# A change to a kernel

A Trainium2 kernel in raw Bass. Each change is traced through the code before it is run; then its result is given, and at the end why.

## The inputs

From the reference program:

~~~python
D_MODEL = 1024
BATCH = 1
SEQ = 256
DEPTH = 2
MIX_WIDTH = D_MODEL
HEAD_DIM = 64
DA_WIDTH = MIX_WIDTH // 2
DA_HEADS = DA_WIDTH // (2 * HEAD_DIM)
SB_WIDTH = MIX_WIDTH - DA_WIDTH
SB_HEADS = SB_WIDTH // HEAD_DIM
ROPE_DIM = HEAD_DIM // 4
ROPE_THETA = 500000.0
Q_BLOCK = 128
N_GROUPS = 4
EXPERTS_PER_GROUP = 8
N_EXPERTS = N_GROUPS * EXPERTS_PER_GROUP
TOP_K_IN_GROUP = 2
EXPERT_FF = D_MODEL // 4
RMS_EPS = 1e-6
PROJ_WIDTH = 3 * DA_WIDTH + 3 * SB_WIDTH
SPLITS = [DA_WIDTH, 2 * DA_WIDTH, 3 * DA_WIDTH, 3 * DA_WIDTH + SB_WIDTH, 3 * DA_WIDTH + 2 * SB_WIDTH]
kernel_name = 'hybrid_diffattn_stickbreak_hmoe'
_drawn_inputs = setup_inputs
def setup_inputs(seed: int = 0) -> dict:
    key = jax.random.key(seed)
    ks = jax.random.split(key, 20)
    L, D = DEPTH, D_MODEL
    f32 = jnp.float32
    def normal(k, shape, scale):
        return jax.random.normal(k, shape, f32) * scale
    def gain(k, shape):
        return 1.0 + 0.02 * jax.random.normal(k, shape, f32)
    return {
        'x': normal(ks[0], (BATCH, SEQ, D), 1.0),
        'norm1_g': gain(ks[1], (L, D)),
        'w_in': normal(ks[2], (L, D, PROJ_WIDTH), D ** -0.5),
        'q_norm_g': gain(ks[3], (L, HEAD_DIM)),
        'k_norm_g': gain(ks[4], (L, HEAD_DIM)),
        'lambda_q1': normal(ks[5], (L, HEAD_DIM), 0.1),
        'lambda_k1': normal(ks[6], (L, HEAD_DIM), 0.1),
        'lambda_q2': normal(ks[7], (L, HEAD_DIM), 0.1),
        'lambda_k2': normal(ks[8], (L, HEAD_DIM), 0.1),
        'da_out_g': gain(ks[9], (L, 2 * HEAD_DIM)),
        'sb_out_g': gain(ks[10], (L, HEAD_DIM)),
        'w_out': normal(ks[11], (L, MIX_WIDTH, D), MIX_WIDTH ** -0.5),
        'norm2_g': gain(ks[12], (L, D)),
        'w_router_group': normal(ks[13], (L, D, N_GROUPS), D ** -0.5),
        'b_router_group': normal(ks[14], (L, N_GROUPS), 0.01),
        'w_router_expert': normal(ks[15], (L, D, N_EXPERTS), D ** -0.5),
        'b_router_expert': normal(ks[16], (L, N_EXPERTS), 0.01),
        'w_gate': normal(ks[17], (L, N_EXPERTS, D, EXPERT_FF), D ** -0.5),
        'w_up': normal(ks[18], (L, N_EXPERTS, D, EXPERT_FF), D ** -0.5),
        'w_down': normal(ks[19], (L, N_EXPERTS, EXPERT_FF, D), EXPERT_FF ** -0.5),
    }
def setup_inputs(seed=0):
    import zlib
    import numpy as np
    out = dict(_drawn_inputs(seed))
    spreads = {}
    factors = {'da_out_g': 2.68,
     'b_router_group': 7.639,
     'b_router_expert': 9.212,
     'sb_out_g': 3.746,
     'norm2_g': 3.092}
    for name, (base, spread) in spreads.items():
        noise = np.random.default_rng([zlib.crc32(name.encode()), seed]).standard_normal(out[name].shape)
        drawn = base * np.exp(spread * noise) if base else spread * noise
        out[name] = jnp.asarray(drawn.astype(out[name].dtype))
    for name, factor in factors.items():
        out[name] = (out[name] * factor).astype(out[name].dtype)
    return out
~~~

## The kernel

This version passes the check below. Parts that the changes do not touch are left out, as marked.

~~~python
import math
from contextlib import ExitStack
import concourse.bass as bass
import numpy as np
from concourse import mybir
F32 = mybir.dt.float32
I32 = mybir.dt.int32
ALU = mybir.AluOpType
ACT = mybir.ActivationFunctionType
AX = mybir.AxisListType
P = 128
D = 1024
SEQ = 256
DEPTH = 2
TT = SEQ // P
KC = D // P
HD = 64
PAIRS = 4
HALF = D // 2
GROUPS, PER_GROUP, EXPERTS = 4, 8, 32
FF = D // 4
FC = FF // P
LANES = 4
SLOTS = P // LANES
ROUNDS = SEQ // SLOTS
SETS = EXPERTS // LANES
ROPE = HD // 8
ROPE_THETA = 500000.0
EPS = 1e-6
SCALE = HD ** -0.5
NEG = -1e30
BIG = 64.0
DA_Q, DA_K, DA_V, SB_Q, SB_K, SB_V = range(6)
ORDER = [DA_Q, DA_K, SB_Q, SB_K, DA_V, SB_V]
BLOCKS = len(ORDER) + 2
SLOTS_W = 6
SIDE = SLOTS_W
UNITS = BLOCKS + EXPERTS
def block_slot(l, i):
    a, b = ((0, 1), (4, 5)) if l % 2 == 0 else ((4, 5), (0, 1))
    return (a + b + (2, 3) + a)[i]
def lane_slot(l, g, j):
    if j < 2:
        return block_slot(l, 2 + j - 2 * (g % 2))
    return SIDE if j == 2 and g % 2 else j
SB_ORDER = [4, 5, 0, 1, 2, 3]
PROJ_BANK = [(4, 5), (6, 7), (4, 5), (6, 7), (4, 5), (4, 5)]
QKT_BANK = [(0, 1), (2, 3), (2, 3), (0, 1)]
DAS_BANK = [(0, 1), (2, 3), (0, 1)]
DAT_BANK = [6, 7, 6]
SB_BANK = [0, 1, 6, 7, 2, 3]
DAO_BANK = [2, 3]
SBO_BANK = [4, 5]
OT_BANK = [(0, 1), (6, 7)]
OP_BANK = [(2, 4), (3, 5)]
SC_BANK = [(6, 7), (4, 5)]
C_ID, C_GE, C_LT, C_ONE, C_MQ, C_MS, C_IOTA, C_REV, C_OFF, C_COS, C_SIN, C_END = np.cumsum(
# ... lines 58 to 76 left out
def decoder(nc, const, x, norm1_g, w_in, q_norm_g, k_norm_g, lambda_q1, lambda_k1, lambda_q2, lambda_k2,
            da_out_g, sb_out_g, w_out, norm2_g, w_router_group, b_router_group, w_router_expert,
            b_router_expert, w_gate, w_up, w_down, out):
    with ExitStack() as ctx:
        def sb(name, shape, dt=F32):
            return ctx.enter_context(nc.sbuf_tensor(name, shape, dt))
        def sem(name):
            return ctx.enter_context(nc.semaphore(name))
        wbuf = sb("wbuf", [P, SLOTS_W + 1, KC * HALF])
        dnbuf = sb("dnbuf", [P, LANES, FC * D])
        x_sb = sb("x_sb", [P, TT, D])
        xn = sb("xn", [P, TT, D])
        hTbuf = sb("hTbuf", [P, KC * SEQ])
        qkT = sb("qkT", [P, 4 * PAIRS * SEQ])
        cst = sb("cst", [P, C_END])
        g1 = sb("g1", [P, D])
        g2 = sb("g2", [P, D])
        wr = sb("wr", [P, KC, GROUPS + EXPERTS])
        br = sb("br", [P, GROUPS + EXPERTS])
        qkg = sb("qkg", [P, 2, HD])
        dag = sb("dag", [P, 2 * HD])
        sbg = sb("sbg", [P, HD])
        lamv = sb("lamv", [P, 4, HD])
        lams = sb("lams", [P, 4])
        ssq = sb("ssq", [P, TT])
        rstd = sb("rstd", [P, TT])
# ... lines 103 to 122 left out
        ident = cst[:, C_ID:C_GE]
# ... lines 124 to 126 left out
        def over(ap, n):
            return ap.unsqueeze(1).broadcast_to([P, n, ap.shape[1]])
        hT = hTbuf[:, :].rearrange("p (k t) -> p k t", k=KC)
# ... lines 130 to 141 left out
        def take(n):
            at[0] += n
            return qkT[:, at[0] - n:at[0]]
# ... lines 145 to 155 left out
        ps = [ctx.enter_context(nc.psum_tensor(f"bank{i}", [P, HALF], F32)) for i in range(8)]
        ident_in, const_in = sem("ident_in"), sem("const_in")
        x_in = [sem(f"x_in{t}") for t in range(TT)]
        g1_in = [sem(f"g1_in{l}") for l in range(DEPTH)]
        par_in = [sem(f"par_in{l}") for l in range(DEPTH)]
        block_in = [sem(f"block_in{i}") for i in range(BLOCKS)]
        block0_rest_in = sem("block0_rest_in")
        gu_in = [[sem(f"gu_in{p}{j}") for j in range(LANES)] for p in range(2)]
        dn_in = [sem(f"dn_in{j}") for j in range(LANES)]
        out_done = sem("out_done")
        norm_r, h_ready = sem("norm_r"), sem("h_ready")
        hT_ps, hT_d, hT_a = sem("hT_ps"), sem("hT_d"), sem("hT_a")
        proj_ps, proj_out, slot_used = sem("proj_ps"), sem("proj_out"), sem("slot_used")
        qk_ss, qk_r, qk_normed = sem("qk_ss"), sem("qk_r"), sem("qk_normed")
        qkT_ps, qkT_d, qkT_a = sem("qkT_ps"), sem("qkT_d"), sem("qkT_a")
        lam_dot, lam_exp = sem("lam_dot"), sem("lam_exp")
        da_ps, da_max, da_exp, da_mix = sem("da_ps"), sem("da_max"), sem("da_exp"), sem("da_mix")
# ... lines 173 to 177 left out
        oproj_ps, x_attn = sem("oproj_ps"), sem("x_attn")
        lg_ps, rt_diff, rt_exp, rt_asg = sem("lg_ps"), sem("rt_diff"), sem("rt_exp"), sem("rt_asg")
        pos_ps, routed = sem("pos_ps"), sem("routed")
        STEPS = ["sel_ready", "selw_ready", "gathered", "selwT_ps", "hg_d", "hg_a", "selwT_out", "gu_ps", "gate_exp",
# ... lines 182 to 184 left out
        x_moe, x_more, x_done = sem("x_moe"), sem("x_more"), sem("x_done")
        dn_used = sem("dn_used")
        PE_MORE = [more[n] for n in ("gathered", "selwT_ps", "gu_ps", "actT_ps", "dn0_ps", "dn1_ps", "sc0_ps", "sc1_ps")]
        ACT_MORE = [more[n] for n in ("hg_a", "gate_exp", "y_a")]
        DVE_MORE = [more[n] for n in ("sel_ready", "selw_ready", "hg_d", "selwT_out", "act_out", "actT_out", "y_d")] + [x_more]
        def bcast(v, n):
            return v.unsqueeze(0).broadcast_to([P, n])
        def params(l):
            yield qkg[:, 0, :], bcast(q_norm_g[l], HD)
            yield qkg[:, 1, :], bcast(k_norm_g[l], HD)
            for n, v in enumerate((lambda_q1, lambda_k1, lambda_q2, lambda_k2)):
                yield lamv[:, n, :], bcast(v[l], HD)
            yield dag[:, :], bcast(da_out_g[l], 2 * HD)
            yield sbg[:, :], bcast(sb_out_g[l], HD)
            yield g2[:, :], bcast(norm2_g[l], D)
            yield wr[:, :, 0:GROUPS], w_router_group[l].rearrange("(p k) n -> p k n", k=KC)
            yield wr[:, :, GROUPS:], w_router_expert[l].rearrange("(p k) n -> p k n", k=KC)
            yield br[:, 0:GROUPS], bcast(b_router_group[l], GROUPS)
            yield br[:, GROUPS:], bcast(b_router_expert[l], EXPERTS)
        N_PAR = 13 * 16
        w_gate_e = w_gate.rearrange("l e (p k) f -> (l e) p (k f)", k=KC)
        w_up_e = w_up.rearrange("l e (p k) f -> (l e) p (k f)", k=KC)
        w_down_e = w_down.rearrange("l e (p c) d -> (l e) p (c d)", c=FC)
        MORE = ROUNDS - 1
        GATHERS = SETS + 1
        def second_round_early(eng, n_set, most, early):
            with eng.If(most > SLOTS):
                early(eng.snap(n_set * MORE + 1))
# ... lines 213 to 234 left out
        def _(sp_):
            def load_block(l, i):
                free = l * UNITS + (-LANES, -LANES, 0, 0, 0, 0, 1, 2)[i]
                if free > 0:
                    sp_.wait_ge(slot_used, free)
                w, c = (w_in, ORDER[i] * HALF) if i < len(ORDER) else (w_out, (i - len(ORDER)) * HALF)
                dst = wbuf[:, block_slot(l, i), :].rearrange("p (k c) -> p k c", k=KC)
                src = w[l, :, c:c + HALF].rearrange("(k p) c -> p k c", p=P)
                if i == 0:
                    sp_.dma_start(dst[:, 0:KC // 2, :], src[:, 0:KC // 2, :]).then_inc(block_in[0], 16)
                    sp_.dma_start(dst[:, KC // 2:, :], src[:, KC // 2:, :]).then_inc(block0_rest_in, 16)
                else:
                    sp_.dma_start(dst, src).then_inc(block_in[i], 16)
            def load_gu(l, g, parity, j):
                e = g * LANES + (l * EXPERTS + j)
                for h, w in enumerate((w_gate_e, w_up_e)):
                    sp_.dma_start(wbuf[:, lane_slot(l, parity, j), h * KC * FF:(h + 1) * KC * FF], w[e])\
                       .then_inc(gu_in[parity][j], 16)
            def load_set(l, g, parity, lanes=(0, 1, 2)):
                sp_.wait_ge(slot_used, g * LANES + (l * UNITS + BLOCKS - LANES))
                for j in lanes:
                    load_gu(l, g, parity, j)
                sp_.wait_ge(slot_used, g * LANES + (l * UNITS + BLOCKS))
                load_gu(l, g, parity, 3)
                sp_.wait_ge(dn_used, g + l * SETS)
                for j in range(LANES):
                    load_dn(l, g, j)
            def load_dn(l, g, j):
                sp_.dma_start(dnbuf[:, j, :], w_down_e[g * LANES + (l * EXPERTS + j)]).then_inc(dn_in[j], 16)
            sp_.dma_start(x_sb[:, 0, :], x[0, 0:P, :]).then_inc(x_in[0], 16)
            sp_.dma_start(g1[:, :], bcast(norm1_g[0], D)).then_inc(g1_in[0], 16)
            sp_.dma_start(ident, const[:, C_ID:C_GE]).then_inc(ident_in, 16)
            sp_.dma_start(x_sb[:, 1, :], x[0, P:2 * P, :]).then_inc(x_in[1], 16)
            for l in range(DEPTH):
                for i in range(BLOCKS):
                    load_block(l, i)
                    if l == 0 and i == 0:
                        sp_.dma_start(cst[:, C_GE:], const[:, C_GE:]).then_inc(const_in, 16)
                        for dst, src in params(0):
                            sp_.dma_start(dst, src).then_inc(par_in[0], 16)
                for j in range(LANES):
                    sp_.wait_ge(slot_used, l * UNITS + 3 + j)
                    load_gu(l, 0, 0, j)
                sp_.wait_ge(o_ready, (l + 1) * TT)
                for j in range(LANES):
                    load_dn(l, 0, j)
                load_gu(l, 1, 1, 2)
                load_set(l, 1, 1, (0, 1))
                with sp_.Fori(1, SETS // 2) as h:
                    load_set(l, sp_.snap(h * 2), 0)
                    load_set(l, sp_.snap(h * 2 + 1), 1)
            sp_.wait_ge(x_done, DEPTH)
            sp_.dma_start(out[0].rearrange("(t p) d -> p t d", p=P), x_sb[:, :, :]).then_inc(out_done, 16)
            sp_.wait_ge(out_done, 16)
        @block.gpsimd
        def _(pool):
            for l in range(1, DEPTH):
                pool.wait_ge(routed, l)
                nc.gpsimd.dma_start(g1[:, :], bcast(norm1_g[l], D)).then_inc(g1_in[l], 16)
                for dst, src in params(l):
                    nc.gpsimd.dma_start(dst, src).then_inc(par_in[l], 16)
        @block.scalar
        def _(act):
            act.preload_act_table_set("natural_log_exp_and_others")
            def scales(out_ap, in_ap, width):
                nc.scalar.activation(out_ap, in_ap, ACT.Ln, bias=EPS, scale=1.0 / width)
                act.drain()
                return nc.scalar.activation(out_ap, out_ap, ACT.Exp, scale=-0.5)
            def norm(l, t):
                nc.scalar.activation(y, x_sb[:, t, :], ACT.Square, accum_out=ssq[:, t:t + 1])
                act.drain()
                scales(rstd[:, t:t + 1], ssq[:, t:t + 1], D).then_inc(norm_r, 1)
            def hT_half(n, t):
                act.wait_ge(hT_ps, n * 2 * TT + 2 * t + 2)
                nc.scalar.copy(hT[:, 4:8, t * P:(t + 1) * P],
                               ps[2 * t + 1][:, :].rearrange("p (k c) -> p k c", k=4)).then_inc(hT_a, 1)
            def proj_tile(l, i, t):
                act.wait_ge(proj_ps, l * 12 + 2 * i + t + 1)
                if i in (2, 3):
                    act.wait_ge(qkT_ps, l * 8 + 2 * (i - 2) + 2)
                dst = stage[:, i % 2, t, :] if i < 4 else v_sb[:, t, i - 4, :]
                nc.scalar.activation(dst, ps[PROJ_BANK[i][t]][:, :], ACT.Copy, scale=rstd[:, t:t + 1]).then_inc(proj_out, 1)
            def proj(l, i):
                for t in range(TT):
                    proj_tile(l, i, t)
            def qk_scale(l, i):
                act.wait_ge(qk_ss, l * 2 + i + 1)
                scales(hr[:, i * 16:i * 16 + 16], hss[:, i * 16:i * 16 + 16], HD).then_inc(qk_r, 1)
            def qkT_half(l, i):
                act.wait_ge(qkT_ps, l * 8 + 2 * i + 2)
                nc.scalar.copy(qk[:, i, :, P:2 * P], ps[QKT_BANK[i][1]][:, :].rearrange("p (a c) -> p a c", a=PAIRS))\
                  .then_inc(qkT_a, 1)
            def softmax_exp(l, u):
                act.wait_ge(da_max, l * 3 + u + 1)
                keys = P if u == 0 else 2 * P
                heads = HALF // keys
                for e in range(2):
                    for h in range(heads):
                        c = e * heads + h
                        s = s_da[:, u, e, h * keys:(h + 1) * keys]
                        last = nc.scalar.activation(s, s, ACT.Exp, bias=dmax[:, u, c:c + 1],
                                                    accum_out=dsum[:, u, c:c + 1])
                act.drain().then_inc(da_exp, 1)
            def softplus_ln(l, ws):
                for w in ws:
                    n = SB_ORDER.index(w)
                    act.wait_ge(sb_abs, l * 6 + n + 1)
                    nc.scalar.activation(sp[w], sp[w], ACT.Exp)
                act.drain()
                for w in ws:
                    nc.scalar.activation(sp[w], sp[w], ACT.Ln, bias=1.0).then_inc(sb_ln, 1)
            def daT_copy(l, u):
                act.wait_ge(daT_ps, l * 3 + u + 1)
                nc.scalar.copy(aT[u], ps[DAT_BANK[u]][:, :].rearrange("p (b c) -> p b c", b=4)).then_inc(daT_out, 1)
            def break_exp(l, w):
                act.wait_ge(sb_arg, l * 6 + SB_ORDER.index(w) + 1)
                nc.scalar.activation(zm[:, w, :], zm[:, w, :], ACT.Exp).then_inc(sb_a, 1)
            def gather_copy(s, n, dst):
                act.wait_ge(s["gathered"], n)
                nc.scalar.copy(dst[:, 4:8, :], ps[1][:, :].rearrange("p (k s) -> p k s", k=4)).then_inc(s["hg_a"], 1)
            def gate(s, n):
                act.wait_ge(s["gu_ps"], n)
                nc.scalar.activation(eg, ps[2][:, 0:FF], ACT.Exp, scale=-1.0).then_inc(s["gate_exp"], 1)
            def y_copy(s, n):
                act.wait_ge(s["dn1_ps"], n)
                nc.scalar.copy(y[:, HALF:], ps[5][:, :]).then_inc(s["y_a"], 1)
            def early(n):
                gather_copy(more, n, hgT_more)
                gate(more, n)
            def late(n):
                y_copy(more, n)
            def whole(n, r):
                early(n)
                late(n)
            for l in range(DEPTH):
                if l == 0:
                    act.wait_ge(x_in[0], 16)
                else:
                    act.wait_ge(x_done, l)
                norm(l, 0)
                hT_half(2 * l, 0)
                if l == 0:
                    act.wait_ge(x_in[1], 16)
                norm(l, 1)
                hT_half(2 * l, 1)
                act.wait_ge(lam_dot, l + 1)
                nc.scalar.activation(lams[:, 2:4], lams[:, 0:2], ACT.Exp).then_inc(lam_exp, 1)
                proj(l, 0)
                qk_scale(l, 0)
                proj(l, 1)
                qk_scale(l, 1)
# ... lines 386 to 410 left out
                for t in range(TT):
                    act.wait_ge(o_ps, l * TT + t + 1)
                    nc.scalar.activation(osq[:, 2 * t, :], ps[DAO_BANK[t]][:, :], ACT.Square)
                    nc.scalar.activation(osq[:, 2 * t + 1, :], ps[SBO_BANK[t]][:, :], ACT.Square)
                    act.drain().then_inc(o_sq, 1)
                    act.wait_ge(o_ss, l * TT + t + 1)
                    scales(oss[:, t, 12:16], oss[:, t, 0:4], 2 * HD)
                    scales(oss[:, t, 16:24], oss[:, t, 4:12], HD)
                    act.drain().then_inc(o_r, 1)
                for t in range(TT):
                    act.wait_ge(oT_ps, l * 4 + 2 * t + 2)
                    nc.scalar.copy(hT[:, 4:8, t * P:(t + 1) * P],
                                   ps[OT_BANK[t][1]][:, :].rearrange("p (k c) -> p k c", k=4)).then_inc(oT_a, 1)
                for t in range(TT):
                    act.wait_ge(x_attn, l * 2 * TT + 2 * (t + 1))
                    norm(l, t)
                    hT_half(2 * l + 1, t)
                act.wait_ge(rt_diff, 2 * l + 1)
                nc.scalar.activation(r4[:, 1], r4[:, 0], ACT.Exp).then_inc(rt_exp, 1)
                act.wait_ge(rt_diff, 2 * l + 2)
                nc.scalar.activation(rs[:, 5, :], rs[:, 4, :], ACT.Exp).then_inc(rt_exp, 1)
                act.wait_ge(routed, l + 1)
                gather_copy(first, l * GATHERS + 1, hgT)
# ... lines 434 to 438 left out
                    y_copy(first, act.snap(g + l * SETS + 1))
                    further_rounds(act, g + l * SETS, most, late, whole, ACT_MORE)
        @block.vector
        def _(dve):
            V = nc.vector
            gap = dve.drain
            def hT_half(n, t):
                dve.wait_ge(hT_ps, n * 2 * TT + 2 * t + 1)
                V.tensor_copy(hT[:, 0:4, t * P:(t + 1) * P],
                              ps[2 * t][:, :].rearrange("p (k c) -> p k c", k=4)).then_inc(hT_d, 1)
            def qk_norm(l, i):
                b = stage[:, i, :, :]
                rows = b.rearrange("p t c -> p (t c)")
                heads = rows.rearrange("p (h c) -> p h c", c=HD)
                dve.wait_ge(proj_out, l * 12 + 2 * i + 2)
                V.tensor_tensor(sq, rows, rows, ALU.mult)
                gap()
                V.tensor_reduce(hss[:, i * 16:i * 16 + 16], sq.rearrange("p (h c) -> p h c", c=HD),
                                AX.X, ALU.add).then_inc(qk_ss, 1)
                dve.wait_ge(qk_r, l * 2 + i + 1)
                V.tensor_tensor(heads, heads, hr[:, i * 16:i * 16 + 16].unsqueeze(2).broadcast_to([P, 16, HD]), ALU.mult)
                gap()
                V.tensor_tensor(heads, heads, over(qkg[:, i, :], 16), ALU.mult)
                gap()
                for t in range(TT):
                    h = b[:, t, :].rearrange("p (h c) -> p h c", c=HD)
                    first, second = h[:, :, 0:ROPE], h[:, :, ROPE:2 * ROPE]
                    cos = over(cst[:, C_COS + t * ROPE:C_COS + (t + 1) * ROPE], 8)
                    sin = over(cst[:, C_SIN + t * ROPE:C_SIN + (t + 1) * ROPE], 8)
                    part = [rope[:, n, t * 8 * ROPE:(t + 1) * 8 * ROPE].rearrange("p (h c) -> p h c", c=ROPE) for n in range(4)]
                    V.tensor_tensor(part[0], first, cos, ALU.mult)
                    V.tensor_tensor(part[1], second, sin, ALU.mult)
                    V.tensor_tensor(part[2], second, cos, ALU.mult)
                    V.tensor_tensor(part[3], first, sin, ALU.mult)
                gap()
                for t in range(TT):
                    h = b[:, t, :].rearrange("p (h c) -> p h c", c=HD)
                    part = [rope[:, n, t * 8 * ROPE:(t + 1) * 8 * ROPE].rearrange("p (h c) -> p h c", c=ROPE) for n in range(4)]
                    V.tensor_tensor(h[:, :, 0:ROPE], part[0], part[1], ALU.subtract)
                    last = V.tensor_tensor(h[:, :, ROPE:2 * ROPE], part[2], part[3], ALU.add)
                gap().then_inc(qk_normed, 1)
            def qkT_half(l, i):
                dve.wait_ge(qkT_ps, l * 8 + 2 * i + 1)
                V.tensor_copy(qk[:, i, :, 0:P], ps[QKT_BANK[i][0]][:, :].rearrange("p (a c) -> p a c", a=PAIRS))\
                 .then_inc(qkT_d, 1)
# ... lines 484 to 512 left out
            def sb_scores(l, ws):
                for w in ws:
                    heads = 4 if w >= 4 else 2
                    mask = cst[:, C_MS:C_MS + (P if w >= 4 else 2 * P)]
                    dve.wait_ge(sb_ps, l * 6 + SB_ORDER.index(w) + 1)
                    V.scalar_tensor_tensor(zm[:, w, :].rearrange("p (h c) -> p h c", h=heads),
                                           ps[SB_BANK[w]][:, :].rearrange("p (h c) -> p h c", h=heads),
                                           SCALE, over(mask, heads), ALU.mult, ALU.add)
                gap()
                for w in ws:
                    V.scalar_tensor_tensor(sp[w], zm[:, w, :], -1.0, zm[:, w, :], ALU.mult, ALU.min).then_inc(sb_abs, 1)
            def sb_softplus(l, ws):
                for w in ws:
                    dve.wait_ge(sb_ln, l * 6 + SB_ORDER.index(w) + 1)
                    V.scalar_tensor_tensor(sp[w], zm[:, w, :], 0.0, sp[w], ALU.max, ALU.add).then_inc(sb_sp, 1)
            def sb_argument(l, w):
                dve.wait_ge(sb_cum, l * 6 + SB_ORDER.index(w) + 1)
                V.tensor_tensor(zm[:, w, :], zm[:, w, :], ps[SB_BANK[w]][:, :], ALU.subtract).then_inc(sb_arg, 1)
            def first_of(onehot, values, top, weights):
                V.tensor_tensor(onehot, values, top.unsqueeze(2).broadcast_to(list(values.shape)), ALU.is_equal)
                gap()
                V.tensor_tensor(onehot, onehot, over(weights, TT), ALU.mult)
                gap()
                V.tensor_reduce(rs[:, 7, :], onehot, AX.X, ALU.max)
                gap()
                V.tensor_tensor(onehot, onehot, rs[:, 7, :].unsqueeze(2).broadcast_to(list(values.shape)), ALU.is_equal)
                gap()
# ... lines 540 to 562 left out
            def gather_copy(s, n, dst, dst_w, bank):
                dve.wait_ge(s["gathered"], n)
                V.tensor_copy(dst[:, 0:4, :], ps[0][:, :].rearrange("p (k s) -> p k s", k=4)).then_inc(s["hg_d"], 1)
                dve.wait_ge(s["selwT_ps"], n)
                V.tensor_copy(dst_w.rearrange("p t s -> p (t s)"), ps[bank][:, 0:TT * P]).then_inc(s["selwT_out"], 1)
            def activate(s, n):
                dve.wait_ge(s["gate_exp"], n)
                V.tensor_scalar(rg, eg, 1.0, None, ALU.add)
                gap()
                V.reciprocal(rg, rg)
                gap()
                V.tensor_tensor(tg, ps[2][:, 0:FF], rg, ALU.mult)
                gap()
                V.tensor_tensor(act_sb.rearrange("p (c f) -> p f c", c=FC),
                                ps[2][:, FF:2 * FF].rearrange("p (f c) -> p f c", c=FC),
                                tg.rearrange("p (f c) -> p f c", c=FC), ALU.mult).then_inc(s["act_out"], 1)
            def act_copy(s, n):
                dve.wait_ge(s["actT_ps"], n)
                V.tensor_copy(actT.rearrange("p c s -> p (c s)"), ps[3][:, 0:FF]).then_inc(s["actT_out"], 1)
            def into_x(s, n, done):
                dve.wait_ge(s["dn0_ps"], n)
                V.tensor_copy(y[:, 0:HALF], ps[4][:, :]).then_inc(s["y_d"], 1)
                for t in range(TT):
                    dve.wait_ge(s[f"sc{t}_ps"], n)
                    for h in range(2):
                        c = slice(h * HALF, (h + 1) * HALF)
                        V.tensor_tensor(x_sb[:, t, c], x_sb[:, t, c], ps[SC_BANK[t][h]][:, :], ALU.add)
                gap().then_inc(done, 1)
# ... lines 591 to 598 left out
                def early(m, r=1):
                    select(more, g, r)
                    gather_copy(more, m, hgT_more, selwT_more, 7)
                    activate(more, m)
                def late(m):
                    act_copy(more, m)
                    into_x(more, m, x_more)
                def whole(m, r):
                    early(m, r)
                    late(m)
# ... lines 609 to 613 left out
            V.memset(pos[:, :, EXPERTS:], -1.0)
            V.memset(wgt[:, :, EXPERTS:], 0.0)
            for l in range(DEPTH):
                lam_init = 0.8 - 0.6 * math.exp(-0.3 * l)
                dve.wait_ge(g1_in[l], 16)
                for t in range(TT):
                    if l == 0:
                        dve.wait_ge(x_in[t], 16)
                    V.tensor_tensor(xn[:, t, :], x_sb[:, t, :], g1[:, :], ALU.mult).then_inc(h_ready, 1)
                for t in range(TT):
                    hT_half(2 * l, t)
                if l == 0:
                    dve.wait_ge(const_in, 16)
                dve.wait_ge(par_in[l], N_PAR)
                prod = sq[:, 0:2 * HD].rearrange("p (n c) -> p n c", n=2)
                V.tensor_tensor(prod, lamv[:, 0:4:2, :], lamv[:, 1:4:2, :], ALU.mult)
                gap()
# ... lines 631 to 674 left out
                for t in range(TT):
                    for h in range(2):
                        dve.wait_ge(oproj_ps, l * 4 + 2 * t + h + 1)
                        c = slice(h * HALF, (h + 1) * HALF)
                        V.tensor_tensor(x_sb[:, t, c], x_sb[:, t, c], ps[OP_BANK[t][h]][:, :], ALU.add).then_inc(x_attn, 1)
                        if t == 1 and h == 0:
                            hT_half(2 * l + 1, 0)
                    gap()
                    V.tensor_tensor(xn[:, t, :].rearrange("p (k c) -> p c k", k=KC),
                                    x_sb[:, t, :].rearrange("p (c k) -> p c k", k=KC),
                                    g2[:, :].rearrange("p (c k) -> p c k", k=KC), ALU.mult).then_inc(h_ready, 1)
                hT_half(2 * l + 1, 1)
                dve.wait_ge(hT_ps, (2 * l + 2) * 2 * TT)
                for t in range(TT):
                    dve.wait_ge(norm_r, 4 * l + 2 + t + 1)
                    V.tensor_scalar(xn[:, t, :], xn[:, t, :], rstd[:, t:t + 1], None, ALU.mult)
                dve.wait_ge(lg_ps, l + 1)
                for t in range(TT):
                    V.scalar_tensor_tensor(lg[:, t, :], ps[4][:, t * 64:t * 64 + GROUPS + EXPERTS], rstd[:, t:t + 1],
                                           br[:, :], ALU.mult, ALU.add)
                gap()
                gl, el = lg[:, :, 0:GROUPS], lg[:, :, GROUPS:]
                V.tensor_reduce(rs[:, 0, :], gl, AX.X, ALU.max)
                gap()
                V.tensor_tensor(r4[:, 0], gl, rs[:, 0, :].unsqueeze(2).broadcast_to([P, TT, GROUPS]), ALU.subtract).then_inc(rt_diff, 1)
                first_of(r4[:, 2], gl, rs[:, 0, :], cst[:, C_REV:C_REV + GROUPS])
                V.tensor_scalar(r4[:, 3], r4[:, 2], -NEG, NEG, ALU.mult, ALU.add)
# ... lines 702 to 744 left out
                with dve.Fori(0, SETS // 2) as pair:
                    for parity in range(2):
                        expert_set(l, dve.snap(pair * 2 + parity), parity)
                gap().then_inc(x_done, 1)
        @block.tensor
        def _(pe):
            MM, TR = nc.tensor.matmul, nc.tensor.transpose
            def transpose_x(n, t):
                pe.wait_ge(h_ready, n * TT + t + 1)
                for k in range(KC):
                    last = TR(ps[2 * t + k // 4][:, (k % 4) * P:(k % 4 + 1) * P], xn[:, t, k * P:(k + 1) * P], ident)
                    if k % 4 == 3:
                        last.then_inc(hT_ps, 1)
            def block_of(l, i):
                return wbuf[:, block_slot(l, i), :].rearrange("p (k c) -> p k c", k=KC)
            def proj_tile(l, i, t):
                if t == 0:
                    pe.wait_ge(block_in[i], (l + 1) * 16)
                if i == 0:
                    pe.wait_ge(hT_d, 2 * l * TT + t + 1)
                    pe.wait_ge(hT_a, 2 * l * TT + t + 1)
                if i >= 2:
                    before = i - 1 if i == 5 else i - 2
                    pe.wait_ge(proj_out, l * 12 + 2 * before + t + 1)
                w = block_of(l, i)
                for k in range(KC):
                    if i == 0 and k == KC // 2:
                        pe.wait_ge(block0_rest_in, (l + 1) * 16)
                    last = MM(ps[PROJ_BANK[i][t]][:, :], hT[:, k, t * P:(t + 1) * P], w[:, k, :],
                              start=(k == 0), stop=(k == KC - 1))
                last.then_inc(proj_ps, 1)
                if t == TT - 1:
                    pe.drain().then_inc(slot_used, 1)
            def proj(l, i):
                for t in range(TT):
                    proj_tile(l, i, t)
            def transpose_qk(l, i):
                if i < 2:
                    pe.wait_ge(qk_normed, l * 2 + i + 1)
                else:
                    pe.wait_ge(proj_out, l * 12 + 2 * i + 2)
                if i == 0:
                    pe.wait_ge(hT_a, 2 * l * TT + TT)
                    pe.wait_ge(hT_d, 2 * l * TT + TT)
                if i >= 2:
                    pe.wait_ge(da_max, l * 3 + i)
                for t in range(TT):
                    for a in range(PAIRS):
                        last = TR(ps[QKT_BANK[i][t]][:, a * P:(a + 1) * P], stage[:, i % 2, t, a * P:(a + 1) * P], ident)
                    last.then_inc(qkT_ps, 1)
            def da_scores(l, u):
                keys = P if u == 0 else 2 * P
                heads = HALF // keys
                q0 = 0 if u == 0 else P
                a0 = 2 if u == 2 else 0
                for h in range(heads):
                    for e in range(2):
                        rows = slice(e * HD, (e + 1) * HD)
                        last = MM(ps[DAS_BANK[u][e]][:, h * keys:(h + 1) * keys], qk[rows, 0, a0 + h, q0:q0 + P],
                                  qk[rows, 1, a0 + h, 0:keys], start=True, stop=True)
                pe.drain().then_inc(da_ps, 1)
# ... lines 806 to 816 left out
            def da_transpose(l, u):
                pe.wait_ge(da_mix, l * 3 + u + 1)
                for b in range(4):
                    last = TR(ps[DAT_BANK[u]][:, b * P:(b + 1) * P], s_da[:, u, 0, b * P:(b + 1) * P], ident)
                last.then_inc(daT_ps, 1)
            def cumulate(l, w):
                pe.wait_ge(sb_sp, l * 6 + SB_ORDER.index(w) + 1)
                MM(ps[SB_BANK[w]][:, :], tri_ge, sp[w], start=True, stop=(w >= 4))
                if w < 4:
                    MM(ps[SB_BANK[w]][:, :].rearrange("p (h q) -> p h q", h=2)[:, :, P:], ones,
                       sp[4 + w % 2][:, (w // 2) * 2 * P:(w // 2 + 1) * 2 * P].rearrange("p (h q) -> p h q", h=2),
                       start=False, stop=True)
                pe.drain().then_inc(sb_cum, 1)
            def router(l, t):
                pe.wait_ge(hT_d, (2 * l + 1) * TT + t + 1)
                pe.wait_ge(hT_a, (2 * l + 1) * TT + t + 1)
                for k in range(KC):
                    last = MM(ps[4][:, t * 64:t * 64 + GROUPS + EXPERTS], hT[:, k, t * P:(t + 1) * P], wr[:, k, :],
                              start=(k == 0), stop=(k == KC - 1))
                if t == TT - 1:
                    last.then_inc(lg_ps, 1)
            def ranks(l):
                pe.wait_ge(rt_asg, 2 * l + 1)
                MM(ps[5][:, 0:TT * EXPERTS], tri_lt, asg[:, 0:TT, :], start=True, stop=False)
                MM(ps[5][:, EXPERTS:2 * EXPERTS], ones, asg[:, 0, :], start=False, stop=True)
                pe.wait_ge(rt_asg, 2 * l + 2)
                MM(ps[5][:, 2 * EXPERTS:3 * EXPERTS], ones, asg[:, TT, :], start=True, stop=True).then_inc(pos_ps, 1)
            def gather(s, n):
                pe.wait_ge(s["sel_ready"], n)
                for k in range(KC):
                    for t in range(TT):
                        last = MM(ps[k // 4][:, (k % 4) * P:(k % 4 + 1) * P], xn[:, t, k * P:(k + 1) * P], sel[:, t, :],
                                  start=(t == 0), stop=(t == TT - 1))
                last.then_inc(s["gathered"], 1)
            def transpose_weights(s, n, bank):
                pe.wait_ge(s["selw_ready"], n)
                for t in range(TT):
                    last = TR(ps[bank][:, t * P:(t + 1) * P], selw[:, t, :], ident)
                last.then_inc(s["selwT_ps"], 1)
            def gate_up(s, n, src, slots):
                pe.wait_ge(s["hg_d"], n)
                pe.wait_ge(s["hg_a"], n)
                for k in range(KC):
                    for j in range(LANES):
                        w = wbuf[:, slots[j], :].rearrange("p (a k f) -> p a k f", a=2, k=KC)
                        MM(ps[2][j * SLOTS:(j + 1) * SLOTS, :].rearrange("p (a f) -> p a f", a=2),
                           src[:, k, j * SLOTS:(j + 1) * SLOTS], w[:, :, k, :], start=(k == 0), stop=(k == KC - 1))
                pe.drain().then_inc(s["gu_ps"], 1)
            def transpose_act(s, n):
                pe.wait_ge(s["act_out"], n)
                for c in range(FC):
                    last = TR(ps[3][:, c * P:(c + 1) * P], act_sb[:, c * P:(c + 1) * P], ident)
                last.then_inc(s["actT_ps"], 1)
                pe.wait_ge(s["actT_out"], n)
            def down(s):
                for h in range(2):
                    for c in range(FC):
                        for j in range(LANES):
                            MM(ps[4 + h][j * SLOTS:(j + 1) * SLOTS, :], actT[:, c, j * SLOTS:(j + 1) * SLOTS],
                               dnbuf[:, j, c * D + h * HALF:c * D + (h + 1) * HALF], start=(c == 0), stop=(c == FC - 1))
                    pe.drain().then_inc(s[f"dn{h}_ps"], 1)
            def scatter(s, n, weights):
                pe.wait_ge(s["y_d"], n)
                pe.wait_ge(s["y_a"], n)
                for t in range(TT):
                    for h in range(2):
                        last = MM(ps[SC_BANK[t][h]][:, :], weights[:, t, :], y[:, h * HALF:(h + 1) * HALF], start=True, stop=True)
                    last.then_inc(s[f"sc{t}_ps"], 1)
# ... lines 885 to 899 left out
                def early(m):
                    pe.wait_ge(first["hg_d"], g + (l * GATHERS + 2))
                    pe.wait_ge(first["hg_a"], g + (l * GATHERS + 2))
                    gather(more, m)
                    transpose_weights(more, m, 7)
                    gate_up(more, m, hgT_more, slots)
                    pe.wait_ge(more["selwT_out"], m)
                    with pe.If(most <= 2 * SLOTS):
                        pe.sem_inc(slot_used, LANES)
                def late(m):
                    transpose_act(more, m)
                    pe.wait_ge(x_moe, g + (l * SETS + 2))
                    down(more)
                    with pe.If(most <= 2 * SLOTS):
                        pe.sem_inc(dn_used, 1)
                    pe.wait_ge(more["selwT_out"], m)
                    scatter(more, m, selwT_more)
                def whole(m, r):
                    pe.wait_ge(x_more, m)
                    gather(more, m)
                    transpose_weights(more, m, 7)
                    gate_up(more, m, hgT_more, slots)
                    transpose_act(more, m)
                    down(more)
                    pe.wait_ge(more["selwT_out"], m)
                    scatter(more, m, selwT_more)
# ... lines 926 to 931 left out
                pe.wait_ge(first["selwT_out"], g + (l * GATHERS + 2))
                scatter(first, n, selwT2[parity])
                further_rounds(pe, g + l * SETS, most, late, whole, PE_MORE)
                with pe.If(most > 2 * SLOTS):
                    pe.sem_inc(slot_used, LANES)
                    pe.sem_inc(dn_used, 1)
            pe.wait_ge(ident_in, 16)
            for l in range(DEPTH):
                for t in range(TT):
                    transpose_x(2 * l, t)
                proj(l, 0)
                proj(l, 1)
                transpose_qk(l, 0)
                proj(l, 2)
                transpose_qk(l, 1)
                pe.wait_ge(qkT_d, l * 4 + 2)
# ... lines 948 to 980 left out
                for t in range(TT):
# ... lines 982 to 988 left out
                    for hh in range(2 * PAIRS):
# ... lines 990 to 994 left out
                        if t == 1:
                            MM(ps[SBO_BANK[t]][:, cols], zm[:, 4 + e, a * P:(a + 1) * P], v_sb[:, 1, 1, cols],
                               start=False, stop=True)
                    pe.drain().then_inc(o_ps, 1)
                for t in range(TT):
                    pe.wait_ge(o_ready, l * TT + t + 1)
                    for k in range(KC):
                        last = TR(ps[OT_BANK[t][k // 4]][:, (k % 4) * P:(k % 4 + 1) * P], xn[:, t, k * P:(k + 1) * P], ident)
                        if k % 4 == 3:
                            last.then_inc(oT_ps, 1)
                    pe.wait_ge(oT_d, l * TT + t + 1)
                    pe.wait_ge(oT_a, l * TT + t + 1)
                    for h in range(2):
                        if t == 1 and h == 1:
                            transpose_x(2 * l + 1, 0)
                        i = len(ORDER) + h
                        pe.wait_ge(block_in[i], (l + 1) * 16)
                        w = block_of(l, i)
                        for k in range(KC):
                            last = MM(ps[OP_BANK[t][h]][:, :], hT[:, k, t * P:(t + 1) * P], w[:, k, :],
                                      start=(k == 0), stop=(k == KC - 1))
                        last.then_inc(oproj_ps, 1)
                        if t == 1:
                            pe.drain().then_inc(slot_used, 1)
                router(l, 0)
                transpose_x(2 * l + 1, 1)
                router(l, 1)
                ranks(l)
                pe.wait_ge(routed, l + 1)
                gather(first, l * GATHERS + 1)
                transpose_weights(first, l * GATHERS + 1, 6)
                pe.wait_ge(first["selwT_out"], l * GATHERS + 1)
# ... lines 1027 to 1029 left out
NAMES = ["x", "norm1_g", "w_in", "q_norm_g", "k_norm_g", "lambda_q1", "lambda_k1", "lambda_q2", "lambda_k2",
         "da_out_g", "sb_out_g", "w_out", "norm2_g", "w_router_group", "b_router_group", "w_router_expert",
         "b_router_expert", "w_gate", "w_up", "w_down"]
def kernel(**inputs):
    import concourse.bacc as bacc
    from concourse.bass_utils import run_bass_kernel_spmd
    nc = bacc.Bacc("TRN2", target_bir_lowering=False, num_devices=1)
    arrays = {"in_const": shape_constants()}
    arrays |= {f"in_{n}": np.ascontiguousarray(inputs[n]) for n in NAMES}
    aps = [nc.dram_tensor(n, a.shape, mybir.dt.from_np(a.dtype), kind="ExternalInput").ap() for n, a in arrays.items()]
    out = nc.dram_tensor("out_0", (1, SEQ, D), F32, kind="ExternalOutput").ap()
    decoder(nc, *aps, out)
    return run_bass_kernel_spmd(nc, [arrays], core_ids=[0]).results[0]["out_0"]
~~~

## The check

Each version is built for the chip and then run in the instruction-level simulator with its race detector on. The run must end, and the outputs must be finite and agree with the reference within bounds. A version can fail by a data race, a semaphore race, a deadlock, NaN or inf, wrong values, a read of memory that it has not written, or a refusal by the build. The simulator fills memory that was never written with NaN and refuses most reads of bytes that still belong to an earlier tile.

## Change 1, to the kernel above

~~~diff
--- before.py
+++ after.py
@@ -89,7 +89,8 @@
         hTbuf = sb("hTbuf", [P, KC * SEQ])
         qkT = sb("qkT", [P, 4 * PAIRS * SEQ])
         cst = sb("cst", [P, C_END])
-        g1 = sb("g1", [P, D])
+        g1T = sb("g1T", [P, KC])
+        g2T = sb("g2T", [P, KC])
         g2 = sb("g2", [P, D])
         wr = sb("wr", [P, KC, GROUPS + EXPERTS])
         br = sb("br", [P, GROUPS + EXPERTS])
@@ -163,7 +164,7 @@
         gu_in = [[sem(f"gu_in{p}{j}") for j in range(LANES)] for p in range(2)]
         dn_in = [sem(f"dn_in{j}") for j in range(LANES)]
         out_done = sem("out_done")
-        norm_r, h_ready = sem("norm_r"), sem("h_ready")
+        norm_r = sem("norm_r")
         hT_ps, hT_d, hT_a = sem("hT_ps"), sem("hT_d"), sem("hT_a")
         proj_ps, proj_out, slot_used = sem("proj_ps"), sem("proj_out"), sem("slot_used")
         qk_ss, qk_r, qk_normed = sem("qk_ss"), sem("qk_r"), sem("qk_normed")
@@ -189,6 +190,8 @@
         DVE_MORE = [more[n] for n in ("sel_ready", "selw_ready", "hg_d", "selwT_out", "act_out", "actT_out", "y_d")] + [x_more]
         def bcast(v, n):
             return v.unsqueeze(0).broadcast_to([P, n])
+        def gain1(l):
+            return norm1_g[l].rearrange("(p k) -> p k", k=KC)
         def params(l):
             yield qkg[:, 0, :], bcast(q_norm_g[l], HD)
             yield qkg[:, 1, :], bcast(k_norm_g[l], HD)
@@ -197,11 +200,12 @@
             yield dag[:, :], bcast(da_out_g[l], 2 * HD)
             yield sbg[:, :], bcast(sb_out_g[l], HD)
             yield g2[:, :], bcast(norm2_g[l], D)
+            yield g2T[:, :], norm2_g[l].rearrange("(p k) -> p k", k=KC)
             yield wr[:, :, 0:GROUPS], w_router_group[l].rearrange("(p k) n -> p k n", k=KC)
             yield wr[:, :, GROUPS:], w_router_expert[l].rearrange("(p k) n -> p k n", k=KC)
             yield br[:, 0:GROUPS], bcast(b_router_group[l], GROUPS)
             yield br[:, GROUPS:], bcast(b_router_expert[l], EXPERTS)
-        N_PAR = 13 * 16
+        N_PAR = 14 * 16
         w_gate_e = w_gate.rearrange("l e (p k) f -> (l e) p (k f)", k=KC)
         w_up_e = w_up.rearrange("l e (p k) f -> (l e) p (k f)", k=KC)
         w_down_e = w_down.rearrange("l e (p c) d -> (l e) p (c d)", c=FC)
@@ -239,7 +243,7 @@
                     sp_.wait_ge(slot_used, free)
                 w, c = (w_in, ORDER[i] * HALF) if i < len(ORDER) else (w_out, (i - len(ORDER)) * HALF)
                 dst = wbuf[:, block_slot(l, i), :].rearrange("p (k c) -> p k c", k=KC)
-                src = w[l, :, c:c + HALF].rearrange("(k p) c -> p k c", p=P)
+                src = w[l, :, c:c + HALF].rearrange("(p k) c -> p k c" if i < len(ORDER) else "(k p) c -> p k c", p=P)
                 if i == 0:
                     sp_.dma_start(dst[:, 0:KC // 2, :], src[:, 0:KC // 2, :]).then_inc(block_in[0], 16)
                     sp_.dma_start(dst[:, KC // 2:, :], src[:, KC // 2:, :]).then_inc(block0_rest_in, 16)
@@ -262,8 +266,8 @@
             def load_dn(l, g, j):
                 sp_.dma_start(dnbuf[:, j, :], w_down_e[g * LANES + (l * EXPERTS + j)]).then_inc(dn_in[j], 16)
             sp_.dma_start(x_sb[:, 0, :], x[0, 0:P, :]).then_inc(x_in[0], 16)
-            sp_.dma_start(g1[:, :], bcast(norm1_g[0], D)).then_inc(g1_in[0], 16)
             sp_.dma_start(ident, const[:, C_ID:C_GE]).then_inc(ident_in, 16)
+            sp_.dma_start(g1T[:, :], gain1(0)).then_inc(g1_in[0], 16)
             sp_.dma_start(x_sb[:, 1, :], x[0, P:2 * P, :]).then_inc(x_in[1], 16)
             for l in range(DEPTH):
                 for i in range(BLOCKS):
@@ -290,7 +294,7 @@
         def _(pool):
             for l in range(1, DEPTH):
                 pool.wait_ge(routed, l)
-                nc.gpsimd.dma_start(g1[:, :], bcast(norm1_g[l], D)).then_inc(g1_in[l], 16)
+                nc.gpsimd.dma_start(g1T[:, :], gain1(l)).then_inc(g1_in[l], 16)
                 for dst, src in params(l):
                     nc.gpsimd.dma_start(dst, src).then_inc(par_in[l], 16)
         @block.scalar
@@ -303,11 +307,14 @@
             def norm(l, t):
                 nc.scalar.activation(y, x_sb[:, t, :], ACT.Square, accum_out=ssq[:, t:t + 1])
                 act.drain()
-                scales(rstd[:, t:t + 1], ssq[:, t:t + 1], D).then_inc(norm_r, 1)
-            def hT_half(n, t):
+                scales(rstd[:, t:t + 1], ssq[:, t:t + 1], D)
+                act.drain().then_inc(norm_r, 1)
+            def hT_half(n, t, gain):
                 act.wait_ge(hT_ps, n * 2 * TT + 2 * t + 2)
-                nc.scalar.copy(hT[:, 4:8, t * P:(t + 1) * P],
-                               ps[2 * t + 1][:, :].rearrange("p (k c) -> p k c", k=4)).then_inc(hT_a, 1)
+                for k in range(4):
+                    last = nc.scalar.activation(hT[:, 4 + k, t * P:(t + 1) * P], ps[2 * t + 1][:, k * P:(k + 1) * P],
+                                                ACT.Copy, scale=gain[:, 4 + k:5 + k])
+                last.then_inc(hT_a, 1)
             def proj_tile(l, i, t):
                 act.wait_ge(proj_ps, l * 12 + 2 * i + t + 1)
                 if i in (2, 3):
@@ -367,16 +374,15 @@
                 early(n)
                 late(n)
             for l in range(DEPTH):
-                if l == 0:
-                    act.wait_ge(x_in[0], 16)
-                else:
-                    act.wait_ge(x_done, l)
-                norm(l, 0)
-                hT_half(2 * l, 0)
-                if l == 0:
-                    act.wait_ge(x_in[1], 16)
-                norm(l, 1)
-                hT_half(2 * l, 1)
+                act.wait_ge(g1_in[l], 16)
+                for t in range(TT):
+                    hT_half(2 * l, t, g1T)
+                for t in range(TT):
+                    if l == 0:
+                        act.wait_ge(x_in[t], 16)
+                    else:
+                        act.wait_ge(x_done, l)
+                    norm(l, t)
                 act.wait_ge(lam_dot, l + 1)
                 nc.scalar.activation(lams[:, 2:4], lams[:, 0:2], ACT.Exp).then_inc(lam_exp, 1)
                 proj(l, 0)
@@ -421,10 +427,11 @@
                     act.wait_ge(oT_ps, l * 4 + 2 * t + 2)
                     nc.scalar.copy(hT[:, 4:8, t * P:(t + 1) * P],
                                    ps[OT_BANK[t][1]][:, :].rearrange("p (k c) -> p k c", k=4)).then_inc(oT_a, 1)
+                act.wait_ge(par_in[l], N_PAR)
                 for t in range(TT):
                     act.wait_ge(x_attn, l * 2 * TT + 2 * (t + 1))
+                    hT_half(2 * l + 1, t, g2T)
                     norm(l, t)
-                    hT_half(2 * l + 1, t)
                 act.wait_ge(rt_diff, 2 * l + 1)
                 nc.scalar.activation(r4[:, 1], r4[:, 0], ACT.Exp).then_inc(rt_exp, 1)
                 act.wait_ge(rt_diff, 2 * l + 2)
@@ -442,10 +449,10 @@
         def _(dve):
             V = nc.vector
             gap = dve.drain
-            def hT_half(n, t):
+            def hT_half(n, t, gain):
                 dve.wait_ge(hT_ps, n * 2 * TT + 2 * t + 1)
-                V.tensor_copy(hT[:, 0:4, t * P:(t + 1) * P],
-                              ps[2 * t][:, :].rearrange("p (k c) -> p k c", k=4)).then_inc(hT_d, 1)
+                V.tensor_tensor(hT[:, 0:4, t * P:(t + 1) * P], ps[2 * t][:, :].rearrange("p (k c) -> p k c", k=4),
+                                gain[:, 0:4].unsqueeze(2).broadcast_to([P, 4, P]), ALU.mult).then_inc(hT_d, 1)
             def qk_norm(l, i):
                 b = stage[:, i, :, :]
                 rows = b.rearrange("p t c -> p (t c)")
@@ -617,11 +624,7 @@
                 lam_init = 0.8 - 0.6 * math.exp(-0.3 * l)
                 dve.wait_ge(g1_in[l], 16)
                 for t in range(TT):
-                    if l == 0:
-                        dve.wait_ge(x_in[t], 16)
-                    V.tensor_tensor(xn[:, t, :], x_sb[:, t, :], g1[:, :], ALU.mult).then_inc(h_ready, 1)
-                for t in range(TT):
-                    hT_half(2 * l, t)
+                    hT_half(2 * l, t, g1T)
                 if l == 0:
                     dve.wait_ge(const_in, 16)
                 dve.wait_ge(par_in[l], N_PAR)
@@ -678,16 +681,13 @@
                         c = slice(h * HALF, (h + 1) * HALF)
                         V.tensor_tensor(x_sb[:, t, c], x_sb[:, t, c], ps[OP_BANK[t][h]][:, :], ALU.add).then_inc(x_attn, 1)
                         if t == 1 and h == 0:
-                            hT_half(2 * l + 1, 0)
-                    gap()
-                    V.tensor_tensor(xn[:, t, :].rearrange("p (k c) -> p c k", k=KC),
-                                    x_sb[:, t, :].rearrange("p (c k) -> p c k", k=KC),
-                                    g2[:, :].rearrange("p (c k) -> p c k", k=KC), ALU.mult).then_inc(h_ready, 1)
-                hT_half(2 * l + 1, 1)
-                dve.wait_ge(hT_ps, (2 * l + 2) * 2 * TT)
+                            hT_half(2 * l + 1, 0, g2T)
+                hT_half(2 * l + 1, 1, g2T)
                 for t in range(TT):
                     dve.wait_ge(norm_r, 4 * l + 2 + t + 1)
-                    V.tensor_scalar(xn[:, t, :], xn[:, t, :], rstd[:, t:t + 1], None, ALU.mult)
+                    V.scalar_tensor_tensor(xn[:, t, :].rearrange("p (k c) -> p c k", k=KC),
+                                           x_sb[:, t, :].rearrange("p (c k) -> p c k", k=KC), rstd[:, t:t + 1],
+                                           g2[:, :].rearrange("p (c k) -> p c k", k=KC), ALU.mult, ALU.mult)
                 dve.wait_ge(lg_ps, l + 1)
                 for t in range(TT):
                     V.scalar_tensor_tensor(lg[:, t, :], ps[4][:, t * 64:t * 64 + GROUPS + EXPERTS], rstd[:, t:t + 1],
@@ -749,10 +749,9 @@
         @block.tensor
         def _(pe):
             MM, TR = nc.tensor.matmul, nc.tensor.transpose
-            def transpose_x(n, t):
-                pe.wait_ge(h_ready, n * TT + t + 1)
+            def transpose_x(t):
                 for k in range(KC):
-                    last = TR(ps[2 * t + k // 4][:, (k % 4) * P:(k % 4 + 1) * P], xn[:, t, k * P:(k + 1) * P], ident)
+                    last = TR(ps[2 * t + k // 4][:, (k % 4) * P:(k % 4 + 1) * P], x_chunked[:, t, k, :], ident)
                     if k % 4 == 3:
                         last.then_inc(hT_ps, 1)
             def block_of(l, i):
@@ -935,10 +934,15 @@
                 with pe.If(most > 2 * SLOTS):
                     pe.sem_inc(slot_used, LANES)
                     pe.sem_inc(dn_used, 1)
+            x_chunked = x_sb[:, :, :].rearrange("p t (c k) -> p t k c", k=KC)
             pe.wait_ge(ident_in, 16)
             for l in range(DEPTH):
-                for t in range(TT):
-                    transpose_x(2 * l, t)
+                if l > 0:
+                    pe.wait_ge(x_done, l)
+                for t in range(TT):
+                    if l == 0:
+                        pe.wait_ge(x_in[t], 16)
+                    transpose_x(t)
                 proj(l, 0)
                 proj(l, 1)
                 transpose_qk(l, 0)
@@ -1006,7 +1010,8 @@
                     pe.wait_ge(oT_a, l * TT + t + 1)
                     for h in range(2):
                         if t == 1 and h == 1:
-                            transpose_x(2 * l + 1, 0)
+                            pe.wait_ge(x_attn, l * 2 * TT + 2)
+                            transpose_x(0)
                         i = len(ORDER) + h
                         pe.wait_ge(block_in[i], (l + 1) * 16)
                         w = block_of(l, i)
@@ -1017,7 +1022,8 @@
                         if t == 1:
                             pe.drain().then_inc(slot_used, 1)
                 router(l, 0)
-                transpose_x(2 * l + 1, 1)
+                pe.wait_ge(x_attn, l * 2 * TT + 4)
+                transpose_x(1)
                 router(l, 1)
                 ranks(l)
                 pe.wait_ge(routed, l + 1)
~~~

### Trace

**1. The hunks in order.**
- Buffers: `g1` [P,1024] goes; `g1T`, `g2T` [P,8] come.
- Semaphores: `h_ready` goes.
- `gain1`; `params` gains a `g2T` yield; `N_PAR` = 14*16.
- `load_block`: the w_in source becomes `(p k) c`; w_out stays `(k p) c`.
- SP and Pool load `g1T` in place of `g1`.
- ACT `norm`: drain carries `norm_r`. ACT `hT_half`: four activations with a [P,1] scale from banks 1 and 3. Layer start: both hT halves, then both norms. FFN part: `par_in` wait, hT half before norm.
- DVE `hT_half`: multiply by `gain[:, 0:4]`. Both xn products with a gain go, as does the wait `(2 * l + 2) * 2 * TT`; one `scalar_tensor_tensor` writes xn after `norm_r`.
- PE: `transpose_x(t)` reads `x_chunked`; waits on `x_done`, `x_in`, `x_attn`.

**2. Layout for the projections.** `x_chunked` is `p t (c k) -> p t k c`, so chunk k, column c is feature 8c+k. After transposing, hT[p,k] holds feature 8p+k. The w_in source `(p k) c` puts row 8p+k at [p,k], and `gain1` gives g1T[p,k] = norm1_g[8p+k]. For k=7, p=127 all three give 1023. Block 0's two halves slice k as 0:4 and 4:8 on both sides. w_out multiplies the transposed attention output, read from xn in natural chunks `k * P:(k + 1) * P`, so `(k p)` is still right there. All consistent.

**3. Layout for router and experts.** wr is `(p k) n`, and g2T uses the same order. xn is written as `p (k c) -> p c k` from x_sb `p (c k) -> p c k`: xn[k*128+c] = x[8c+k]*rstd*g2[8c+k]. That is the former value with two factors in another order, so only rounding changes. Router logits still get rstd in `V.scalar_tensor_tensor(lg[...], ..., rstd, br)`, and hT still carries no rstd. No value is doubled or lost.

**4. Parameter count.** 2 qkg + 4 lamv + dag + sbg + g2 + g2T + 2 wr + 2 br = 14, matching 14*16 = 224. DVE reads g1T after `g1_in[l]`, ACT likewise; ACT reads g2T after `par_in[l]`, DVE waited for it near the layer start. Every new buffer has a writer before its first read.

**5. Does layer 1's load overwrite g1T or g2T while they are read?** Pool waits `routed`. Layer 0 reads by ACT end in `hT_a` 3 and 4, which `router` waits for before `lg_ps`, which DVE waits for before routing. DVE's own reads come before that on its queue, and PE awaited `hT_d` too. Both are ordered.

**6. Layer start, PE.** l=0: `ident_in` 16, then `x_in[t]` 16 before each tile. l=1: `x_done` 1, after the DVE drain that ends all `into_x` work. Banks 0 to 3 were last used by the experts: DVE reads precede `x_done`. ACT's printed `y_copy` follows its gather and gate on one queue, PE waits `y_a` in `scatter`, and the final sets reach `x_done` through `sc_ps`. Part of `expert_set` is left out, but the old `h_ready` was issued by DVE after the same drain, so `x_done` carries the same order. hT is overwritten only after `hT_ps`, which PE raises after every earlier matmul; the Trainium skill's TensorE page says matmuls complete in program order.

**7. hT_ps values.** Two per tile, four per pass. l=0: DVE needs 1, 3; ACT 2, 4. FFN: DVE 5, 7; ACT 6, 8. l=1 first pass: DVE 9, 11; ACT 10, 12. PE raises exactly these in order.

**8. FFN handshake, l=0.** DVE adds t=0 h=0,1 (`x_attn` 1, 2), then t=1 h=0 (3), then waits `hT_ps` 5. PE, after t=1 h=0 matmuls, waits `x_attn` 2 and transposes tile 0: it needs nothing from DVE beyond what was already issued. It then runs t=1 h=1; DVE adds it (4). `router(l,0)` waits `hT_d` 3 and `hT_a` 3: ACT has `x_attn` 2 and `hT_ps` 6. PE then waits 4 and transposes tile 1. No cycle. l=1 uses 6 and 8 with the same pattern.

**9. Banks there.** Tile 0 goes to banks 0 and 1; their former content was copied under `oT_d`, `oT_a`, both awaited. Tile 1 goes to banks 2 and 3, which held oproj (0,0) and (1,0); their DVE reads are `x_attn` 1 and 3, covered by 4. Router bank 4 held oproj (0,1), read at `x_attn` 2, before `hT_d` 3. DVE reads bank 5 meanwhile, another bank. Clean.

**10. Was the removed `gap()` or hT_ps wait load-bearing?** The gap ordered x_sb adds before the xn product. Now DVE reads x_sb after `norm_r` 3 and 4, and ACT raised those after `x_attn` 2 and 4, so a semaphore chain covers the read after write. xn's remaining reader was the oT transposes, which precede `hT_ps` 7, already awaited. The gather reads xn after later DVE drains (the `gap()` after lg) and `sel_ready`. The deleted wait guarded only a read of xn that no longer exists.

**11. x_sb overwrites.** Attention adds follow `oproj_ps`; layer-start transposes come earlier on PE, and ACT's norms precede `proj_out`, which PE awaited. `into_x` follows `norm_r` and the router's completion. Ordered.

**12. Norm moved after hT.** `rstd` feeds `proj_tile` as a scale on the same engine; `act.drain()` after `scales` closes this. `norm_r` totals 2 then 4 in layer 0, so `4 * l + 2 + t + 1` fits. `y` is overwritten only after `x_done`, as before. DVE's lambda products could already overlap `norm(l, 1)`, since their old `hT_ps` wait came from PE and not ACT.

**13. ACT's single increment for four writes.** Can chunks 4, 5, 6 be unlanded when `hT_a` fires? The four activations write disjoint columns, none depends on another, and only `last` increments. The Trainium skill's TensorE page calls ACT strict FIFO, and the PSUM page says an attached update fires on completion. That supports the last completion covering the earlier ones. Other printed ACT groups such as `o_sq` put the increment on a drain, so this form is the least exercised one here; some risk stays.

**14. Operands.** ACT Copy from PSUM with a [P,1] fp32 scale has the form of `proj_tile`. DVE takes one PSUM tensor plus one SBUF broadcast. `scalar_tensor_tensor` takes SBUF operands all at partition 0, so no quadrant mismatch. The PE input has a 32-byte free step within one partition row, [128,128] fp32, output within one bank. SBUF use shrinks by about 4 KiB.

**15. Weighing.** Layouts, counts, handshakes and operands all agree. The riskiest new access is PE's read of hT chunks 4 to 6 behind `last.then_inc(hT_a, 1)`, closed by ACT's FIFO order; next is PE's direct read of x_sb, closed by the `x_in`, `x_attn` and `x_done` waits. The forecast is that the version will pass.

Verdict before the run: it passes the check (chance of passing: 85 in 100).

### Result

The version passed the check.

## Why change 1 passed

A near version failed with a data race:

~~~text
RaceCondition: Single-core race (core 0)
READ(rstd) without proper synchronization with prior op WRITE(rstd) which is Activation instruction #14, but this READ is only synchronized with Activation instructions through #13.
Prior Instruction I-411 : ACT Activation out=[dt.float32@rstd_set+1:[[2, 128], [1, 1]]] in=[dt.float32@rstd_set+1:[[2, 128], [1, 1]], 0, -0.5, 0] func=ActivationFunctionType.Exp  update:S[norm_r]++1
Current Instruction I-417 : ACT Activation wait:S[proj_ps]>=2 out=[dt.float32@wbuf_set+25088:[[28672, 128], [1, 512]]] in=[dt.float32@bank5_set:[[512, 128], [1, 512]], 0, dt.float32@rstd_set+1:[[2, 128], [1, 1]], 0] func=ActivationFunctionType.Copy  update:S[proj_out]++1
~~~

From that version to this one:

~~~diff
--- before.py
+++ after.py
@@ -308,5 +308,6 @@
                 nc.scalar.activation(y, x_sb[:, t, :], ACT.Square, accum_out=ssq[:, t:t + 1])
                 act.drain()
-                scales(rstd[:, t:t + 1], ssq[:, t:t + 1], D).then_inc(norm_r, 1)
+                scales(rstd[:, t:t + 1], ssq[:, t:t + 1], D)
+                act.drain().then_inc(norm_r, 1)
             def hT_half(n, t, gain):
                 act.wait_ge(hT_ps, n * 2 * TT + 2 * t + 2)
~~~

The new ACT order broke an ordering that had been implicit. In the starting kernel, `hT_half(2 * l, 1)` followed `norm(l, 1)`. Its `hT_a` increment came after the Exp that writes `rstd[:, 1:2]`. PE waited on `hT_a` in `proj_tile` before raising `proj_ps`, so ACT's wait on `proj_ps` covered that Exp. The change puts both hT halves ahead of both norms, so `hT_a` no longer says anything about `rstd`.

The near version shows the consequence. I-411 is the Exp writing `rstd_set+1`, with only `norm_r` attached. I-417 waits for `S[proj_ps]>=2` and reads that column as its scale, but is synchronized only through Activation #13, while the Exp is #14. Column 0 is likely spared because the drains inside `norm(l, 1)` follow its Exp.

The passing version adds `act.drain().then_inc(norm_r, 1)` after `scales`. This orders the write before later ACT reads, and DVE's `norm_r` waits still follow it.

The message supplies the deciding rule: ACT program order alone does not order a write before a later read. The VectorE page agrees, measuring a stale ScalarE accumulator output used as the next op's `scale`. Other instructions stand between the pair here; the near version on a chip is not run.

The trace in hindsight. Step 12 decided it: `act.drain()` after `scales` closes the `rstd` read in `proj_tile`. It did not say that the moved `hT_half` had supplied this order before. Step 12 also has a false clause: "`y` is overwritten only after `x_done`". In layer 0 the first norms wait for `x_in[t]`, and the later norms of each layer wait for `x_attn`. Step 6 rests partly on left-out lines of `expert_set`. The pass settles step 13's doubt for the checker: one `hT_a` increment on the last of four writes was accepted. It does not settle it for the chip. Step 15 ranked that access as riskiest, whereas the near version broke at `rstd`.

To carry over. When an instruction group with a semaphore increment is moved ahead of a write on the same engine, check whether a later same-engine read of that write relied on the increment, and whether a drain or semaphore now orders the pair.
